# Reordering of the prologue and tail across the Scalar, Vector and Tensor engines, with the gate-logit matmuls interleaved into the first query projection

A Trainium2 kernel in raw Bass, reviewed for correctness before it was run.

## The reference

~~~python
import jax, jax.numpy as jnp
from jax import lax
import numpy as np
D_MODEL = 1024
BATCH = 1
SEQ = 512
DEPTH = 2
N_A_LAYERS = DEPTH // 2
N_B_LAYERS = DEPTH - N_A_LAYERS
EXPAND = 2
D_INNER = EXPAND * D_MODEL
RMS_EPS = 1e-6
GLA_HEADS = 4
GLA_DK = D_MODEL // 2
GLA_DK_HEAD = GLA_DK // GLA_HEADS
GLA_DV_HEAD = D_INNER // GLA_HEADS
GLA_GATE_RANK = 16
GLA_GATE_TAU = 16.0
GLA_CHUNK = 64
A_IN = 2 * GLA_DK + 2 * D_INNER + GLA_GATE_RANK
DIL_GROUPS = ((128, 1), (512, 4), (2048, 16))
N_GROUPS = len(DIL_GROUPS)
DIL_HEADS = 16
DIL_HEAD_DIM = D_INNER // DIL_HEADS
DIL_BLOCK = 128
ALIBI_MAX_EXP = 8.0
B_IN = N_GROUPS * D_INNER + D_INNER
KV_OUT = 2 * N_GROUPS * D_INNER
kernel_name = "yoco_gla_dilated_alibi_hybrid"
def rmsnorm(x, g):
    xf = x.astype(jnp.float32)
    y = xf * lax.rsqrt(jnp.mean(xf * xf, axis=-1, keepdims=True) + RMS_EPS)
    return (y * g.astype(jnp.float32)).astype(x.dtype)
def gla_mixer(h, w_in, w_gate_up, b_gate, g_out, w_out):
    B, S, _ = h.shape
    H, dk, dv, C = GLA_HEADS, GLA_DK_HEAD, GLA_DV_HEAD, GLA_CHUNK
    n = S // C
    proj = h @ w_in
    q, k, v, z, lr = jnp.split(proj, [GLA_DK, 2 * GLA_DK, 2 * GLA_DK + D_INNER, 2 * GLA_DK + 2 * D_INNER], axis=-1)
    log_a = jax.nn.log_sigmoid((lr @ w_gate_up + b_gate).astype(jnp.float32)) / GLA_GATE_TAU
    def chunks(t, d):
        return t.astype(jnp.float32).reshape(B, n, C, H, d).transpose(1, 0, 3, 2, 4)
    qc = chunks(q, dk) * (dk ** -0.5)
    kc, vc, gc = chunks(k, dk), chunks(v, dv), chunks(log_a, dk)
    causal = jnp.tril(jnp.ones((C, C), dtype=bool))
    def step(state, inp):
        qi, ki, vi, gi = inp
        b = jnp.cumsum(gi, axis=2)
        o_inter = jnp.einsum('bhtk,bhkv->bhtv', qi * jnp.exp(b), state)
        diff = b[:, :, :, None, :] - b[:, :, None, :, :]
        decay = jnp.exp(jnp.where(causal[None, None, :, :, None], diff, -jnp.inf))
        attn = jnp.einsum('bhtk,bhsk,bhtsk->bhts', qi, ki, decay)
        o_intra = jnp.einsum('bhts,bhsv->bhtv', attn, vi)
        b_last = b[:, :, -1:, :]
        k_dec = ki * jnp.exp(b_last - b)
        new_state = jnp.exp(b_last[:, :, 0, :])[..., None] * state + jnp.einsum('bhsk,bhsv->bhkv', k_dec, vi)
        return new_state, o_inter + o_intra
    state0 = jnp.zeros((B, H, dk, dv), jnp.float32)
    _, o = lax.scan(step, state0, (qc, kc, vc, gc))
    o = o.transpose(1, 0, 3, 2, 4).reshape(B, S, H, dv)
    o = o * lax.rsqrt(jnp.mean(o * o, axis=-1, keepdims=True) + RMS_EPS) * g_out.astype(jnp.float32)
    o = o.reshape(B, S, D_INNER) * jax.nn.silu(z.astype(jnp.float32))
    return o.astype(h.dtype) @ w_out
def dilated_group(q, k, v, slopes, window, dilation):
    B, S, H, Dh = q.shape
    d = dilation
    n_steps = window // d
    L = S // d
    blk = DIL_BLOCK
    nb = -(-L // blk)
    Lp = nb * blk
    def to_sub(t):
        t = t.astype(jnp.float32).reshape(B, L, d, H, Dh).transpose(0, 2, 1, 3, 4).reshape(B * d, L, H, Dh)
        return jnp.pad(t, ((0, 0), (0, Lp - L), (0, 0), (0, 0)))
    qs, ks, vs = to_sub(q), to_sub(k), to_sub(v)
    qb = qs.reshape(B * d, nb, blk, H, Dh)
    def band(t):
        tp = jnp.pad(t, ((0, 0), (blk, 0), (0, 0), (0, 0)))
        prev = tp[:, :Lp].reshape(B * d, nb, blk, H, Dh)
        return jnp.concatenate([prev, t.reshape(B * d, nb, blk, H, Dh)], axis=2)
    kb, vb = band(ks), band(vs)
    s = jnp.einsum('znqhd,znkhd->znhqk', qb, kb) * (Dh ** -0.5)
    qi = jnp.arange(blk)[:, None]
    ki = jnp.arange(2 * blk)[None, :]
    delta = qi + blk - ki
    key_pos = jnp.arange(nb)[:, None, None] * blk - blk + ki[None]
    valid = (delta >= 0)[None] & (delta <= n_steps)[None] & (key_pos >= 0)
    bias = -slopes[:, None, None] * (delta * d).astype(jnp.float32)[None]
    s = jnp.where(valid[None, :, None], s + bias[None, None], -jnp.inf)
    m = jnp.max(s, axis=-1, keepdims=True)
    p = jnp.exp(s - m)
    l = jnp.sum(p, axis=-1, keepdims=True)
    o = jnp.einsum('znhqk,znkhd->znhqd', p, vb) / l
    lse = (m + jnp.log(l))[..., 0]
    o = o.transpose(0, 1, 3, 2, 4).reshape(B * d, Lp, H, Dh)[:, :L]
    o = o.reshape(B, d, L, H, Dh).transpose(0, 2, 1, 3, 4).reshape(B, S, H, Dh)
    lse = lse.transpose(0, 1, 3, 2).reshape(B * d, Lp, H)[:, :L]
    lse = lse.reshape(B, d, L, H).transpose(0, 2, 1, 3).reshape(B, S, H)
    return o, lse
def dilated_mixer(h, w_in, k_shared, v_shared, w_out):
    B, S, _ = h.shape
    proj = h @ w_in
    qs = proj[..., :N_GROUPS * D_INNER].reshape(B, S, N_GROUPS, DIL_HEADS, DIL_HEAD_DIM)
    z = proj[..., N_GROUPS * D_INNER:]
    n_all = N_GROUPS * DIL_HEADS
    slopes = (2.0 ** (-ALIBI_MAX_EXP * (jnp.arange(n_all, dtype=jnp.float32) + 1.0) / n_all)).reshape(N_GROUPS, DIL_HEADS)
    outs, lses = [], []
    for g, (window, dilation) in enumerate(DIL_GROUPS):
        o_g, lse_g = dilated_group(qs[:, :, g], k_shared[:, :, g], v_shared[:, :, g], slopes[g], window, dilation)
        outs.append(o_g)
        lses.append(lse_g)
    wts = jax.nn.softmax(jnp.stack(lses, axis=0), axis=0)
    o = jnp.sum(wts[..., None] * jnp.stack(outs, axis=0), axis=0)
    o = o.reshape(B, S, D_INNER) * jax.nn.silu(z.astype(jnp.float32))
    return o.astype(h.dtype) @ w_out
def setup_inputs(seed: int = 0) -> dict:
    key = jax.random.key(seed)
    ks = jax.random.split(key, 14)
    f32 = jnp.float32
    nrm = lambda k, shape, fan: jax.random.normal(k, shape, f32) * (fan ** -0.5)
    return {
        "x": jax.random.normal(ks[0], (BATCH, SEQ, D_MODEL), f32),
        "a_norm": 1.0 + 0.02 * jax.random.normal(ks[1], (N_A_LAYERS, D_MODEL), f32),
        "a_w_in": nrm(ks[2], (N_A_LAYERS, D_MODEL, A_IN), D_MODEL),
        "a_w_gate_up": nrm(ks[3], (N_A_LAYERS, GLA_GATE_RANK, GLA_DK), GLA_GATE_RANK),
        "a_b_gate": 0.1 * jax.random.normal(ks[4], (N_A_LAYERS, GLA_DK), f32),
        "a_g_out": 1.0 + 0.02 * jax.random.normal(ks[5], (N_A_LAYERS, GLA_DV_HEAD), f32),
        "a_w_out": nrm(ks[6], (N_A_LAYERS, D_INNER, D_MODEL), D_INNER),
        "kv_norm": 1.0 + 0.02 * jax.random.normal(ks[7], (D_MODEL,), f32),
        "w_kv": nrm(ks[8], (D_MODEL, KV_OUT), D_MODEL),
        "b_norm": 1.0 + 0.02 * jax.random.normal(ks[9], (N_B_LAYERS, D_MODEL), f32),
        "b_w_in": nrm(ks[10], (N_B_LAYERS, D_MODEL, B_IN), D_MODEL),
        "b_w_out": nrm(ks[11], (N_B_LAYERS, D_INNER, D_MODEL), D_INNER),
        "final_norm": 1.0 + 0.02 * jax.random.normal(ks[12], (D_MODEL,), f32),
    }
def reference(x, a_norm, a_w_in, a_w_gate_up, a_b_gate, a_g_out, a_w_out, kv_norm, w_kv, b_norm, b_w_in, b_w_out, final_norm):
    B, S, _ = x.shape
    k_shared = None
    v_shared = None
    for i in range(DEPTH):
        if i < N_A_LAYERS:
            h = rmsnorm(x, a_norm[i])
            x = x + gla_mixer(h, a_w_in[i], a_w_gate_up[i], a_b_gate[i], a_g_out[i], a_w_out[i])
            if i == N_A_LAYERS - 1:
                kv = (rmsnorm(x, kv_norm) @ w_kv).reshape(B, S, 2, N_GROUPS, DIL_HEADS, DIL_HEAD_DIM)
                k_shared, v_shared = kv[:, :, 0], kv[:, :, 1]
        else:
            j = i - N_A_LAYERS
            h = rmsnorm(x, b_norm[j])
            x = x + dilated_mixer(h, b_w_in[j], k_shared, v_shared, b_w_out[j])
    return rmsnorm(x, final_norm)
_drawn_inputs = setup_inputs
def setup_inputs(seed=0):
    import zlib
    import numpy as np
    out = dict(_drawn_inputs(seed))
    spreads = {}
    factors = {'a_g_out': 5.243, 'kv_norm': 8.0, 'b_norm': 8.0, 'final_norm': 2.889}
    for name, (base, spread) in spreads.items():
        noise = np.random.default_rng([zlib.crc32(name.encode()), seed]).standard_normal(out[name].shape)
        drawn = base * np.exp(spread * noise) if base else spread * noise
        out[name] = __import__('jax').numpy.asarray(drawn.astype(out[name].dtype))
    for name, factor in factors.items():
        out[name] = (out[name] * factor).astype(out[name].dtype)
    return out
~~~

## The kernel before

This version passed the check below.

Parts that the change does not touch are left out, as marked.

~~~python
import concourse.bass as bass
from concourse import mybir
from contextlib import ExitStack
FP = mybir.dt.float32
FR = mybir.dt.float32r
I32 = mybir.dt.int32
ALU = mybir.AluOpType
ACT = mybir.ActivationFunctionType
AX = mybir.AxisListType
P = 128
SEQ, DM, DI = 512, 1024, 2048
NB = SEQ // P
KC = DM // P
EPS = 1e-6
GH, DV, RANK = 4, 512, 16
QK_SCALE = 128.0 ** -0.5
VCOL, ZCOL, LRCOL = DM, DM + DI, DM + 2 * DI
HEADS, GROUPS = 16, 3
UW = 256
UE = KC * UW
LEVELS = (64, 32, 16, 8, 4, 2, 1)
NL = len(LEVELS)
BATCHES = HEADS // 2
C_ID, C_TRI, C_DIST, C_MASK = 0, 128, 256, 768
C_SLOPE = C_MASK + 8 * 128
C_END = C_SLOPE + HEADS
G_A, G_KV, G_B, G_OUT = 0, 8, 16, 24
PJ_PRO, AT_PRO = ["A", None] * 2, ["D"] * 13 + ["A"] * 4
PJ_HEAD, AT_HEAD = ["D"] * 8 + ["A", None] * 2 + ["D"] * 16 + [None] * 0, ["D"] * 18 + [None] * 2
PJ_LAST = ["D"] * 24
AT_MID = ["D"] * 8
PJ_FIRST, AT_FIRST = ["A"] * 18 + ["D"] * 2, ["D"] * 8
PJ_BATCH, AT_BATCH = ["A"] * 6 + ["D"] * 8 + ["A"] * 12 + ["D"] * 2, ["A", "D"] * 6 + ["D"] * 8
RSQ = 12
ALL_D, BY_BATCH = ["D"] * 4, ["A", "A", "D", "D"]
# ... lines 36 to 40 left out
PER_HEAD = dict(dv=RSQ + 3, lvd=NL, lve=NL + 1, lvq=NL, bh=1, at_hi=2, ats=1, qd=1, sq=4, vh=4, th=4, oth=4, og=4, g2=2)
PER_BATCH = dict(dv=9, zt=2, nb=1, ex=1, nrm=1)
PRO = adds(PJ_PRO, AT_PRO, [1, 1], dv=2 * RSQ)
HEAD = adds(PJ_HEAD, AT_HEAD, [2, 2, 2, 2, 1, 1, 8, 8], **PER_HEAD)
LAST = adds(PJ_LAST, AT_HEAD, [2, 2, 2, 2, 8, 8], **PER_HEAD)
MID = adds([], AT_MID, [], dv=2 * RSQ)
FIRST = adds(PJ_FIRST, AT_FIRST, [2] * 9 + [1, 1], **PER_BATCH)
BATCH = adds(PJ_BATCH, AT_BATCH, [2] * 3 + [8] + [2] * 6 + [1, 1], og2=2, ob=2, ot2=2, **PER_BATCH)
TAIL = adds(["D"] * 8, AT_BATCH[:12], [8], dv=2 * RSQ)
# ... lines 50 to 64 left out
B_PRO = {"pj_fd": 4}
B_HEAD = after(B_PRO, PRO)
B_LAST = after(B_HEAD, HEAD, GH - 1)
B_MID = after(B_LAST, LAST)
B_FIRST = after(B_MID, MID)
B_BATCH = after(B_FIRST, FIRST)
B_FINAL = after(B_BATCH, BATCH, BATCHES - 2)
B_TAIL = after(B_FINAL, BATCH)
def trunk(nc, x, a_w_in, w_gate_up, a_w_out, w_kv, b_w_in, b_w_out, gains, final_norm, consts, out):
    ctx = ExitStack()
    with ctx:
        def sb(name, shape, dt=FP):
            return ctx.enter_context(nc.sbuf_tensor(name, shape, dt))
        def sem(name):
            return ctx.enter_context(nc.semaphore(name))
# ... lines 80 to 139 left out
        PJ = [ctx.enter_context(nc.psum_tensor(f"PJ{i}", [P, 512], FP)) for i in range(4)]
        AT = [ctx.enter_context(nc.psum_tensor(f"AT{i}", [P, 512], FP)) for i in range(4)]
# ... lines 142 to 164 left out
        def out_unit(w, row, g):
            return (w[:, bass.ds(row, 2), :], 2, DM, g)
        def v_a(h, u):
            return in_unit(w_a, h * DV + (VCOL + u * UW), UW, G_A)
        def z_a(h, u):
# ... lines 170 to 183 left out
        FIRST_QK = [qk_a(0, 0), qk_a(0, 1)]
        LAST_OUT = out_unit(o_b, HEADS - 2, None)
        def unit_view(t, unit):
            _, k, cols, _ = unit
            return t[:, 0:k * cols].rearrange("p (k c) -> p k c", k=k)
        def turns(eng, lo, hi, before, per, body):
            with eng.Fori(0, hi - lo) as i:
                body(i + lo, Span(before, per, i))
        block = ctx.enter_context(nc.Block())
        @block.sync
        def _(sp):
# ... lines 195 to 200 left out
            for b in range(NB):
                sp.dma_start(x1[:, b, :], x[b * P:(b + 1) * P, :]).then_inc(x_in[b], 16)
                if b == 0:
                    sp.dma_start(cst[:, 0:C_DIST], consts[:, 0:C_DIST]).then_inc(c_in, 16)
            sp.dma_start(gain[:, :], gains).then_inc(lr_in, 16)
            sp.dma_start(raw_lr[:, :, :], w_a[:, :, LRCOL:LRCOL + RANK]).then_inc(lr_in, 16)
            sp.dma_start(wup[0:RANK + 1, :], w_gate_up).then_inc(lr_in, 16)
            c = Span(B_PRO, PRO)
            for k, unit in enumerate(FIRST_QK):
# ... lines 210 to 230 left out
        def _(pool):
            pool.memset(lrT[0:32, :], 1.0).then_inc(ones_set, 1)
            def head(h, c):
                pool.wait_ge(bh_done, c("bh", 1))
# ... lines 235 to 244 left out
            head(GH - 1, Span(B_LAST, LAST))
            c = Span(B_TAIL, TAIL)
            pool.wait_ge(fn_in, 16)
            for b in range(NB):
# ... lines 249 to 251 left out
        def _(act):
            def hi(c, k, unit):
                slot = c.parity("unit", k, 2)
                u = c("unit", k)
# ... lines 256 to 260 left out
                for m in range(2):
                    if unit[3] is None:
                        nc.scalar.activation(dst[:, m, :], src[:, m, :], ACT.Copy).then_inc(hi_done, 1)
                        continue
                    for j in range(m * half, (m + 1) * half):
                        ins = nc.scalar.activation(dst[:, j, :], src[:, j, :], ACT.Copy,
                                                   scale=gain[:, unit[3] + j:unit[3] + j + 1])
                    ins.then_inc(hi_done, 1)
# ... lines 269 to 278 left out
            def transposed(c, done):
                for k in range(KC):
                    act.wait_ge(at_full, c("at_full", k + 1))
                    nc.scalar.activation(hT[0][:, k, :], AT[c.parity("at_slots", k, 4)][:, :],
                                         ACT.Copy).then_inc(ht_hi, 1)
            def normalised(c):
                for b in (0, 1, 3):
                    act.wait_ge(dv, c("dv", RSQ * (1 + b // 2)))
                    nc.scalar.activation(big[:, b, :], x1[:, b, :], ACT.Copy, scale=rstd[:, b:b + 1]).then_inc(xn_a, 1)
            c = Span(B_PRO, PRO)
            squares(x1, 0)
            normalised(c)
            act.wait_ge(lr_in, 48)
            for j in range(KC):
                ins = nc.scalar.activation(lr_w[0][:, j, :], raw_lr[:, j, :], ACT.Copy, scale=gain[:, j:j + 1])
            ins.then_inc(lr_hi, 1)
            transposed(c, 0)
            hi(c, 0, FIRST_QK[0])
            hi(c, 1, FIRST_QK[1])
            hi(c, 2, v_a(0, 0))
            for b in range(NB):
                act.wait_ge(u_abs, b + 1)
                nc.scalar.activation(gate[:, b, :], gate[:, b, :], ACT.Exp, scale=-1.0).then_inc(u_exp, 1)
            for b in range(NB):
                act.wait_ge(u_exp, b + 1)
                nc.scalar.activation(lgate[:, b, :], gate[:, b, :], ACT.Ln, bias=1.0).then_inc(u_ln, 1)
            for h in range(GH):
                act.wait_ge(at_full, KC + 6 + h)
                nc.scalar.activation(bT[:, h, :], AT[(KC + 5 + h) % 4][:, :], ACT.Copy).then_inc(at_fa, 1)
            def q_or_k(c, i, tile, pj_index):
                act.wait_ge(pj_full, c("pj_full", pj_index + 1))
                nc.scalar.activation(qk[:, i, :], PJ[tile % 4][:, :], ACT.Copy,
                                     scale=QK_SCALE if i == 0 else 1.0).then_inc(pj_fa, 1)
            for i in range(2):
                q_or_k(c, i, 2 * i, i)
            def head(h, c, last=False, nxt=None):
                units = head_units(h, last) + [nxt(h)]
                b = bh[:, :].rearrange("p (n t) -> p n t", t=P)
                def value_hi(u):
                    for i in range(2):
                        t = 2 * u + i
                        act.wait_ge(pj_full, c("pj_full", t + 1))
                        nc.scalar.activation(vr[0][:, 2 * i:2 * i + 2, u * UW:(u + 1) * UW],
                                             PJ[t % 4][:, :].rearrange("p (s c) -> p s c", s=2),
                                             ACT.Copy).then_inc(vh, 1)
                def tanh(u, i):
                    t = 4 + 2 * u + i
                    act.wait_ge(pj_full, c("pj_full", t + 1))
                    if u:
                        act.wait_ge(pj_fd, c("pj_fd", t - 1))
                        act.wait_ge(head_sq, c("sq", 4))
# ... lines 330 to 334 left out
                def oT_hi(i):
                    act.wait_ge(at_full, c("at_full", NL + 8 + i))
                    nc.scalar.activation(oT[0][:, i, :], AT[c.parity("at_slots", NL + 7 + i, 4)][:, :],
                                         ACT.Copy).then_inc(oth, 1)
                def exps(lo, up):
                    for i in range(lo, up):
                        act.wait_ge(lvd, c("lvd", i + 1))
                        nc.scalar.activation(ee[:, i % 2, :], ee[:, i % 2, :], ACT.Exp).then_inc(lve, 1)
                act.wait_ge(at_fa, c("at_fa", 0))
                w = c("lvq", 0)
                if not isinstance(w, int) or w:
                    act.wait_ge(lvd, c("lvd", 0))
                nc.scalar.activation(bh[:, :].unsqueeze(1), bT[:, bass.ds(h, 1), :], ACT.Copy).then_inc(bh_done, 1)
                exps(0, 2)
                hi(c, 1, units[1])
                exps(2, 4)
                value_hi(0)
                hi(c, 2, units[2])
                exps(4, 6)
                nc.scalar.activation(e1[:, :, :], b[:, 1:4, :], ACT.Exp)
# ... lines 355 to 359 left out
                value_hi(1)
                hi(c, 3, units[3])
                act.wait_ge(at_fd, c("at_fd", NL + 1))
                nc.scalar.activation(at[0][:, 0:4, :], atd[:, :, :], ACT.Copy).then_inc(at_hi, 1)
                for i in range(2):
                    act.wait_ge(at_full, c("at_full", NL + 2 + i))
# ... lines 366 to 403 left out
            def batch(n, c, first=False, nxt=None):
                units = batch_units(n, first) + [nxt]
                def copy(tile, dst, src=None):
                    act.wait_ge(pj_full, c("pj_full", tile + 1))
                    bank = PJ[tile % 4][:, :]
                    nc.scalar.activation(dst, bank if src is None else src(bank), ACT.Copy).then_inc(pj_fa, 1)
                def heads(tile, dst, order):
                    for j in range(2):
                        if order == "tokens":
# ... lines 413 to 416 left out
                        else:
                            copy(tile + j, dst[:, j, :].rearrange("p (r j) -> p r j", r=4),
                                 lambda t: t.rearrange("p (j r) -> p r j", r=4))
                def value(g, tile, i):
                    copy(tile + i, vv[g][:, 2 * i:2 * i + 2, :], lambda t: t.rearrange("p (s c) -> p s c", s=2))
                def values(g, tile):
                    value(g, tile, 0)
                    value(g, tile, 1)
                hi(c, 1, units[1])
                if not first:
                    for t in range(0, 8, 2):
                        act.wait_ge(at_full, c("at_full", t + 1))
                        nc.scalar.activation(pT[:, 4 * t:4 * t + 4, :].rearrange("p a b -> p (a b)"),
                                             AT[c.parity("at_slots", t, 4)][:, :], ACT.Copy).then_inc(at_fa, 1)
                heads(0, qT[0], "blocks")
                hi(c, 2, units[2])
# ... lines 433 to 468 left out
            def attended_act(c):
                for j in range(2):
                    act.wait_ge(at_full, c("at_full", 9 + 2 * j))
                    nc.scalar.activation(o_sum[:, j, :].rearrange("p (b i r) -> p b r i", b=NB, r=4),
                                         AT[c.parity("at_slots", 8 + 2 * j, 4)][:, :].rearrange(
                                             "p (b r i) -> p b r i", b=NB, r=4), ACT.Copy).then_inc(at_fa, 1)
                for j in range(2):
                    act.wait_ge(og2, c("og2", j + 1))
                    nc.scalar.activation(oT2[0][:, j, :], o_sum[:, j, :], ACT.Copy).then_inc(ob, 1)
            batch(0, Span(B_FIRST, FIRST), True, batch_units(1, False)[0])
            turns(act, 1, BATCHES - 1, B_BATCH, BATCH,
# ... lines 480 to 482 left out
            for t in range(0, 8, 2):
                act.wait_ge(at_full, c("at_full", t + 1))
                nc.scalar.activation(pT[:, 4 * t:4 * t + 4, :].rearrange("p a b -> p (a b)"),
                                     AT[c.parity("at_slots", t, 4)][:, :], ACT.Copy).then_inc(at_fa, 1)
            attended_act(c)
            squares(x1, 2 * NB, c("pj_fd", 8))
            for b in (1, 3):
                act.wait_ge(dv, c("dv", RSQ * (1 + b // 2)))
                act.wait_ge(xg_done, b + 1)
                nc.scalar.activation(xg[:, b, :], xg[:, b, :], ACT.Copy, scale=rstd[:, b:b + 1]).then_inc(y_done[b], 1)
        @block.vector
        def _(dve):
# ... lines 495 to 540 left out
            def transposed_lo(c, done):
                for k in range(KC):
                    dve.wait_ge(ht_hi, done + k + 1)
                    nc.vector.tensor_tensor(hT[1][:, k, :], AT[c.parity("at_slots", k, 4)][:, :],
                                            hT[0][:, k, :].bitcast(FP), ALU.subtract).then_inc(at_fd, 1)
            nc.vector.memset(tick, 0.0).then_inc(pj_fd, 4)
            c = Span(B_PRO, PRO)
            dve.wait_ge(sq_done, NB - 2)
            root_steps(c, 0, DM, slice(0, 2))
            normalised(c, NB)
            dve.wait_ge(lr_hi, 1)
            for j in range(KC):
                ins = nc.vector.scalar_tensor_tensor(out=lr_w[1][:, j, :], in0=raw_lr[:, j, :], scalar=gain[:, j:j + 1],
                                                     in1=lr_w[0].bitcast(FP)[:, j, :], op0=ALU.mult, op1=ALU.subtract)
            ins.then_inc(lr_split, 1)
            transposed_lo(c, 0)
            lo(c, 0, FIRST_QK[0])
            lo(c, 1, FIRST_QK[1])
            dve.wait_ge(at_full, KC + 1)
            dve.wait_ge(ones_set, 1)
            nc.vector.tensor_copy(lrT[0:RANK, :], AT[KC % 4][0:RANK, :]).then_inc(at_fd, 1)
            for b in range(NB):
                dve.wait_ge(at_full, KC + 2 + b)
                t = AT[(KC + 1 + b) % 4]
                nc.vector.tensor_scalar(gate[:, b, :].bitcast(I32), t[:, :].bitcast(I32), 0x7FFFFFFF, None,
                                        ALU.bitwise_and).then_inc(u_abs, 1)
            lo(c, 2, v_a(0, 0))
            for b in range(NB):
                dve.wait_ge(u_ln, b + 1)
                nc.vector.scalar_tensor_tensor(out=lgate[:, b, :], in0=AT[(KC + 1 + b) % 4][:, :], scalar=0.0,
                                               in1=lgate[:, b, :], op0=ALU.min, op1=ALU.subtract).then_inc(at_fd, 1)
            def add_out(c, tile, count, first=0, end=8):
                for t in range(first, end):
                    dve.wait_ge(pj_full, c("pj_full", count + t + 1))
                    o = x1[:, t // 2, (t % 2) * 512:(t % 2) * 512 + 512]
                    nc.vector.tensor_tensor(o, PJ[(tile + t) % 4][:, :], o, ALU.add).then_inc(pj_fd, 1)
            def head(h, c, last=False, nxt=None):
                units = head_units(h, last) + [nxt(h)]
                def value_lo(u):
                    for i in range(2):
                        t = 2 * u + i
                        dve.wait_ge(vh, c("vh", t + 1))
# ... lines 583 to 599 left out
                def oT_lo(i):
                    dve.wait_ge(oth, c("oth", i + 1))
                    nc.vector.tensor_tensor(oT[1][:, i, :], AT[c.parity("at_slots", NL + 7 + i, 4)][:, :],
                                            oT[0].bitcast(FP)[:, i, :], ALU.subtract).then_inc(at_fd, 1)
                def decay(i):
# ... lines 605 to 612 left out
                def keep(i):
# ... lines 614 to 625 left out
                    L = LEVELS[i]
# ... lines 627 to 633 left out
                nc.vector.memset(atd[:, :, :], 0.0).then_inc(dv, 1)
                dve.wait_ge(pj_fa, c("pj_fa", 0))
                decay(0)
                decay(1)
# ... lines 638 to 667 left out
                for i in range(2):
                    w = slice(4 + 3 * i, 7 + 3 * i)
                    nc.vector.tensor_tensor(at[1][:, w, :].rearrange("p a b -> p (a b)"),
                                            AT[c.parity("at_slots", NL + 1 + i, 4)][:, 0:384],
                                            at[0][:, w, :].bitcast(FP).rearrange("p a b -> p (a b)"),
                                            ALU.subtract).then_inc(at_fd, 1)
# ... lines 674 to 679 left out
                link(c, 2 + RSQ, v.tensor_scalar(rstd, rstd, 0.5, None, ALU.mult))
                o_tiles = [AT[c.parity("at_slots", NL + 3 + i, 4)] for i in range(NB)]
                for i in range(NB):
                    nc.vector.scalar_tensor_tensor(out=gate[:, i, 0:UW], in0=o_tiles[i][:, 0:UW],
# ... lines 684 to 699 left out
                else:
                    gated(1)
                    lo(c, 5, units[5])
                    lo(c, 6, units[6])
                    for i in range(4):
                        oT_lo(i)
                    lo(c, 7, units[7])
                    add_out(c, 12, 10)
                tile, count, k = (16, 16, 6) if last else (20, 18, 8)
                add_out(c, tile, count, 0, 2)
                lo(c, k, units[k], (0,))
                add_out(c, tile, count, 2, 4)
                lo(c, k, units[k], (1,))
                if not last:
                    add_out(c, tile, count, 4, 8)
            dve.wait_ge(m_in, 16)
            turns(dve, 0, GH - 1, B_HEAD, HEAD, lambda h, c: head(h, c, nxt=lambda h: v_a(h + 1, 0)))
            head(GH - 1, Span(B_LAST, LAST), True, nxt=lambda h: batch_units(0, True)[0])
            c = Span(B_MID, MID)
            add_last(c, -8, 2 * NB)
            normalised(c, 2 * NB)
            transposed_lo(c, KC)
            def swap(c, k, dst, src):
                for a in range(4):
                    for b in range(4):
                        ins = nc.vector.tensor_copy(dst[32 * a:32 * a + 32, :, b], src[32 * b:32 * b + 32, :, a])
                link(c, k, ins)
            def attended(c):
                for j in range(2):
                    dve.wait_ge(at_fa, c("at_fa", 5 + j))
                    dve.wait_ge(at_full, c("at_full", 10 + 2 * j))
                    o = o_sum[:, j, :]
                    by_class = o.rearrange("p (j r) -> p r j", r=4)
                    nc.vector.tensor_tensor(by_class, AT[c.parity("at_slots", 9 + 2 * j, 4)][:, :].rearrange(
                        "p (r j) -> p r j", r=4), by_class, ALU.add).then_inc(at_fd, 1)
                    dve.wait_ge(at_fd, c("at_fd", 5 + j))
# ... lines 736 to 741 left out
            def batch(n, c, first=False, nxt=None, final=False):
                units = batch_units(n, first) + [nxt]
                a0 = 0 if first else 12
                def bias0():
                    for j in range(2):
                        sl = slopes(n, j)
                        t0, t1 = (AT[c.parity("at_slots", a0 + 2 * j + i, 4)] for i in range(2))
                        d = cst[:, C_DIST:C_DIST + 256]
                        dve.wait_ge(at_full, c("at_full", a0 + 2 * j + 1))
# ... lines 751 to 759 left out
                def bias12(g):
                    for j in range(2):
# ... lines 762 to 764 left out
                        nc.vector.scalar_tensor_tensor(
                            out=s12[j][:, :, 128 * (g - 1):128 * g], in0=d.unsqueeze(1).to_broadcast([P, 4, 128]),
                            scalar=slopes(n, j), in1=AT[c.parity("at_slots", t, 4)][:, :].rearrange("p (r k) -> p r k", r=4),
                            op0=ALU.mult, op1=ALU.add).then_inc(at_fd, 1)
                lo(c, 1, units[1])
# ... lines 770 to 806 left out
                link(c, 5, v.tensor_tensor(lsum[:, 0], lsum[:, 0], xch[:, 0], ALU.add))
                swap(c, 6, lsum[:, 1], lsum[:, 0])
                link(c, 7, v.tensor_scalar(lsum[:, :, :, :], lsum[:, :, :, :], 2.0, None, ALU.mult))
                link(c, 8, v.reciprocal(rinv[:, :, :, :], lsum[:, :, :, :]))
                lo(c, k + 7, units[k + 7])
                gate_of(0)
                if not final:
                    lo(c, k + 8, units[k + 8])
                for j in range(2):
                    for b in range(NB):
                        w = slice(max(256 * b - 128, 0), 256 * b + 128)
                        v.tensor_scalar(s0[:, j, w], s0[:, j, w], rinv[:, 0, j, b:b + 1], None, ALU.mult)
                        ins = v.tensor_scalar(s12[j][:, b, :], s12[j][:, b, :], rinv[:, 1, j, b:b + 1], None, ALU.mult)
                ins.then_inc(nrm_done, 1)
                gate_of(1)
                if final:
                    lo(c, k + 8, units[k + 8])
            def slopes(n, j):
                return cst[:, bass.ds(n * 2 + (C_SLOPE + j), 1)]
            def probs_out(c):
                for t in range(1, 8, 2):
                    w = 512 if t < 7 else 256
                    dve.wait_ge(at_full, c("at_full", t + 1))
                    nc.vector.tensor_copy(pT[:, 4 * t:4 * t + w // P, :].rearrange("p a b -> p (a b)"),
                                          AT[c.parity("at_slots", t, 4)][:, 0:w]).then_inc(at_fd, 1)
            batch(0, Span(B_FIRST, FIRST), True, batch_units(1, False)[0])
            turns(dve, 1, BATCHES - 1, B_BATCH, BATCH,
                  lambda n, c: batch(n, c, nxt=batch_units(n + 1, False)[0]))
            batch(BATCHES - 1, Span(B_FINAL, BATCH), nxt=LAST_OUT, final=True)
            c = Span(B_TAIL, TAIL)
            probs_out(c)
            attended(c)
            add_out(c, 0, 0, 0, 4)
            add_last(c, 0, 3 * NB)
            for b in (0, 2):
                if b:
                    dve.wait_ge(sq_done, 3 * NB)
                    root_steps(c, RSQ, DM, slice(2, 4))
                dve.wait_ge(xg_done, b + 1)
                nc.vector.tensor_scalar(xg[:, b, :], xg[:, b, :], rstd[:, b:b + 1], None, ALU.mult).then_inc(y_done[b], 1)
        @block.tensor
        def _(pe):
            def ring(c, plan, name, t, banks, fa, fd, fan, fdn, tail):
                p = t - 4
                while p >= 0 and plan[p] is None:
                    p -= 4
                for who, s, sn in (("A", fa, fan), ("D", fd, fdn)):
# ... lines 854 to 863 left out
                return banks[c.parity(name, t, 4)]
            def pj(c, plan, t):
                tail = BY_BATCH if c.before.get("nb", 0) else ALL_D
                return ring(c, plan, "pj_slots", t, PJ, pj_fa, pj_fd, "pj_fa", "pj_fd", tail)
            def att(c, plan, t):
                return ring(c, plan, "at_slots", t, AT, at_fa, at_fd, "at_fa", "at_fd", None)
            def product(out_ap, stat_, mov, start, stop):
                for i, (a, b) in enumerate(((0, 0), (0, 1), (1, 0))):
                    ins = nc.tensor.matmul(out_ap, stat_[a], mov[b], start=start and i == 0, stop=stop and i == 2)
                return ins
            def weights(c, k, unit):
                slot = c.parity("unit", k, 2)
                return [unit_view(t[slot], unit) for t in (whi, wlo)]
            def split(c, k, m):
                pe.wait_ge(lo_done, c("halves", 2 * k + m + 1))
            def features_out(c, plan, k, unit, tile, parts=None):
                w = weights(c, k, unit)
                for m in range(unit[2] // P):
                    o = pj(c, plan, tile + m)
                    for kk in range(KC):
                        if m == 0 and kk % (KC // 2) == 0:
                            split(c, k, kk // (KC // 2))
                        if m == 0 and parts is not None:
                            pe.wait_ge(at_fd, parts + kk + 1)
                        ins = product(o[:, :], [x_[:, kk, m * P:(m + 1) * P] for x_ in w],
                                      [t[:, kk, :] for t in hT], kk == 0, kk == KC - 1)
                    ins.then_inc(pj_full, 1)
                return ins
            def tokens_out(c, plan, k, unit, tile, pick, midway=None):
                w = weights(c, k, unit)
                for s in range(NB):
                    if s % 2 == 0:
                        o = pj(c, plan, tile + s // 2)
                    for kk in range(KC):
                        if s == 0 and kk % (KC // 2) == 0:
                            split(c, k, kk // (KC // 2))
                        ins = product(o[:, (s % 2) * UW:(s % 2 + 1) * UW], [pick(t, kk, s) for t in hT],
                                      [x_[:, kk, :] for x_ in w], kk == 0, kk == KC - 1)
                    if s % 2 == 1:
                        ins.then_inc(pj_full, 1)
                    if s == 1 and midway:
                        midway()
            def out_proj(c, plan, k, unit, tile, o_parts, c0, midway=None):
                w = weights(c, k, unit)
                for t in range(8):
                    s, nh = t // 2, t % 2
                    o = pj(c, plan, tile + t)
                    for cc in range(2):
                        if t == 0:
# ... lines 913 to 916 left out
                    if t == 3 and midway:
                        midway()
            def block_of(t, kk, s):
                return t[:, kk, s * P:(s + 1) * P]
            def class_of(t, kk, s):
                return t[:, kk, s:SEQ:4]
            def rows_transposed(c, plan, turn):
                def turned_rows(k, blocks):
                    for b in blocks:
                        ins = nc.tensor.transpose(AT[c.parity("at_slots", k, 4)][:, b * P:(b + 1) * P],
                                                  big[:, b, k * P:(k + 1) * P], ident)
                    return ins
                for k in range(4):
                    att(c, plan, k)
                pe.wait_ge(xn_a, 3 * turn + 2)
                for k in range(4):
                    turned_rows(k, (0, 1))
                pe.wait_ge(xn_a, 3 * turn + 3)
                pe.wait_ge(xn_d, turn + 1)
                for k in range(KC):
                    if k >= 4:
                        att(c, plan, k)
                    turned_rows(k, (2, 3) if k < 4 else range(NB)).then_inc(at_full, 1)
            c = Span(B_PRO, PRO)
            pe.wait_ge(c_in, 16)
            rows_transposed(c, AT_PRO, 0)
            pe.wait_ge(lr_split, 1)
            o = att(c, AT_PRO, KC)
            for kk in range(KC):
                pe.wait_ge(at_fd, kk + 1)
                ins = product(o[0:RANK, :], [t[:, kk, :] for t in lr_w], [t[:, kk, :] for t in hT], kk == 0, kk == KC - 1)
            ins.then_inc(at_full, 1)
            features_out(c, PJ_PRO, 0, FIRST_QK[0], 0)
            pe.wait_ge(at_fd, KC + 1)
            pe.wait_ge(lr_in, 48)
            for b in range(NB):
                o = att(c, AT_PRO, KC + 1 + b)
                nc.tensor.matmul(o[:, :], lrT[0:RANK + 1, b * P:(b + 1) * P], wup[0:RANK + 1, :],
                                 start=True, stop=True).then_inc(at_full, 1)
            features_out(c, PJ_PRO, 1, FIRST_QK[1], 2)
            pe.wait_ge(at_fd, KC + 5)
            for h in range(GH):
                o = att(c, AT_PRO, KC + 5 + h)
                for b in range(NB):
                    ins = nc.tensor.matmul(o[:, b * P:(b + 1) * P], lgate[:, b, h * P:(h + 1) * P], tri,
                                           start=True, stop=True)
                ins.then_inc(at_full, 1)
            def head(h, c, last=False):
                units = head_units(h, last)
                plan = PJ_LAST if last else PJ_HEAD
                def level(i):
                    o = att(c, AT_HEAD, i)
                    if i < NL:
                        pe.wait_ge(lvq, c("lvq", i + 1))
                    for b in range(NB):
                        w = slice(b * P, (b + 1) * P)
                        if i < NL:
                            d = qkd[:, i % 2, w]
                            q = d.rearrange("p (n u l) -> p n u l", u=2, l=LEVELS[i])[:, :, 1, :]
                            ins = nc.tensor.matmul(o[:, b * 64:b * 64 + 64].rearrange("p (n l) -> p n l", l=LEVELS[i]),
                                                   d, q, start=True, stop=True)
                        else:
                            ins = nc.tensor.matmul(o[:, w], qk[:, 1, w], qk[:, 0, w], start=True, stop=True)
                    ins.then_inc(at_full, 1)
                def last_levels():
                    level(NL - 1)
                    level(NL)
                    pe.wait_ge(qd_done, c("qd", 1))
                    o = att(c, AT_HEAD, NL + 1)
                    nc.tensor.matmul(o[:, 0:128], kd[:, 0, :], qd[:, 0, :], start=True, stop=True)
                    nc.tensor.matmul(o[:, 128:384], kd[:, 3, :], qd[:, 1:3, :].rearrange("p a b -> p (a b)"),
                                     start=True, stop=True).then_inc(at_full, 1)
                    o = att(c, AT_HEAD, NL + 2)
                    nc.tensor.matmul(o[:, 0:256], kd[:, 1, :], qd[:, 1:3, :].rearrange("p a b -> p (a b)"),
                                     start=True, stop=True)
                    nc.tensor.matmul(o[:, 256:384], kd[:, 2, :], qd[:, 3, :], start=True, stop=True).then_inc(at_full, 1)
                def turn(i):
                    if i < 2:
                        pe.wait_ge(og, c("og", 4))
                    else:
                        pe.wait_ge(g2, c("g2", 2))
                    o = att(c, AT_HEAD, NL + 7 + i)
                    for b in range(NB):
                        ins = nc.tensor.transpose(o[:, b * P:(b + 1) * P], gate[:, b, i * P:(i + 1) * P], ident)
                    ins.then_inc(at_full, 1)
                pe.wait_ge(pj_fa, c("pj_fa", 0))
                tokens_out(c, plan, 0, units[0], 0, block_of, lambda: level(0))
                level(1)
                level(2)
                tokens_out(c, plan, 1, units[1], 2, block_of, lambda: level(3))
                level(4)
                level(5)
                tokens_out(c, plan, 2, units[2], 4, block_of, last_levels)
                pe.wait_ge(ats, c("ats", 1))
                pe.wait_ge(at_fd, c("at_fd", NL + 3))
                pe.wait_ge(pj_fd, c("pj_fd", 4))
                between = {(0, 1): 4, (0, 2): 5, (0, 3): 6, (1, 2): 7, (1, 3): 8, (2, 3): 9}
                for i in range(NB):
                    o = att(c, AT_HEAD, NL + 3 + i)
                    for j in range(i + 1):
                        k = i if j == i else between[j, i]
# ... lines 1018 to 1026 left out
                tokens_out(c, plan, 3, units[3], 6, block_of)
                features_out(c, plan, 4, units[4], 8)
                for i in range(4):
                    turn(i)
                features_out(c, plan, 5, units[5], 10)
                pe.wait_ge(at_fd, c("at_fd", NL + 11))
                out_proj(c, plan, 6, units[6], 12, oT, 0)
                out_proj(c, plan, 7, units[7], 20, oT, 2)
            turns(pe, 0, GH - 1, B_HEAD, HEAD, head)
            head(GH - 1, Span(B_LAST, LAST), True)
            rows_transposed(Span(B_MID, MID), AT_MID, 1)
            def turned(c, plan):
                blocks = []
# ... lines 1040 to 1043 left out
                for t in range(8):
                    o = att(c, plan, t)
                    for i, p in enumerate(blocks[4 * t:4 * t + 4]):
                        ins = nc.tensor.transpose(o[:, i * P:(i + 1) * P], p, ident)
                    ins.then_inc(at_full, 1)
            def attend(c, plan):
                pe.wait_ge(at_fa, c("at_fa", 4))
                pe.wait_ge(at_fd, c("at_fd", 4))
                for j in range(2):
# ... lines 1053 to 1067 left out
            def batch(n, c, first=False):
# ... lines 1069 to 1071 left out
                def scores(g):
                    q, k = qT[g % 2], kT[g % 2]
                    pe.wait_ge(pj_fa, c("pj_fa", 4 * g + 4))
                    for j in range(2):
                        if g == 0:
# ... lines 1077 to 1144 left out
def kernel(x, a_norm, a_w_in, a_w_gate_up, a_b_gate, a_g_out, a_w_out, kv_norm, w_kv, b_norm, b_w_in, b_w_out,
# ... lines 1146 to 1155 left out
    aps = [nc.dram_tensor(f"in_{n}", v.shape, mybir.dt.from_np(v.dtype), kind="ExternalInput").ap() for n, v in a.items()]
    o = nc.dram_tensor("out_y", (SEQ, DM), FP, kind="ExternalOutput").ap()
# ... lines 1158 to 1161 left out
~~~

## The change

The change shortens the critical path at both ends of the kernel. The gate-logit matmuls now run between the K steps of the first query projection, so the Exp/Ln gate chain starts earlier. The splitting of the first value weights moves behind that chain, and the q and k evacuations come before the `bT` copies. The low half of the last output weights is made after the first tail probability copies, and a wait at the start of each head on the Tensor engine is dropped.

~~~diff
--- before.py
+++ after.py
@@ -294,24 +294,24 @@
             ins.then_inc(lr_hi, 1)
             transposed(c, 0)
             hi(c, 0, FIRST_QK[0])
             hi(c, 1, FIRST_QK[1])
-            hi(c, 2, v_a(0, 0))
             for b in range(NB):
                 act.wait_ge(u_abs, b + 1)
                 nc.scalar.activation(gate[:, b, :], gate[:, b, :], ACT.Exp, scale=-1.0).then_inc(u_exp, 1)
             for b in range(NB):
                 act.wait_ge(u_exp, b + 1)
                 nc.scalar.activation(lgate[:, b, :], gate[:, b, :], ACT.Ln, bias=1.0).then_inc(u_ln, 1)
-            for h in range(GH):
-                act.wait_ge(at_full, KC + 6 + h)
-                nc.scalar.activation(bT[:, h, :], AT[(KC + 5 + h) % 4][:, :], ACT.Copy).then_inc(at_fa, 1)
             def q_or_k(c, i, tile, pj_index):
                 act.wait_ge(pj_full, c("pj_full", pj_index + 1))
                 nc.scalar.activation(qk[:, i, :], PJ[tile % 4][:, :], ACT.Copy,
                                      scale=QK_SCALE if i == 0 else 1.0).then_inc(pj_fa, 1)
+            hi(c, 2, v_a(0, 0))
             for i in range(2):
                 q_or_k(c, i, 2 * i, i)
+            for h in range(GH):
+                act.wait_ge(at_full, KC + 6 + h)
+                nc.scalar.activation(bT[:, h, :], AT[(KC + 5 + h) % 4][:, :], ACT.Copy).then_inc(at_fa, 1)
             def head(h, c, last=False, nxt=None):
                 units = head_units(h, last) + [nxt(h)]
                 b = bh[:, :].rearrange("p (n t) -> p n t", t=P)
                 def value_hi(u):
@@ -563,9 +563,8 @@
                 dve.wait_ge(at_full, KC + 2 + b)
                 t = AT[(KC + 1 + b) % 4]
                 nc.vector.tensor_scalar(gate[:, b, :].bitcast(I32), t[:, :].bitcast(I32), 0x7FFFFFFF, None,
                                         ALU.bitwise_and).then_inc(u_abs, 1)
-            lo(c, 2, v_a(0, 0))
             for b in range(NB):
                 dve.wait_ge(u_ln, b + 1)
                 nc.vector.scalar_tensor_tensor(out=lgate[:, b, :], in0=AT[(KC + 1 + b) % 4][:, :], scalar=0.0,
                                                in1=lgate[:, b, :], op0=ALU.min, op1=ALU.subtract).then_inc(at_fd, 1)
@@ -711,8 +710,9 @@
                 add_out(c, tile, count, 2, 4)
                 lo(c, k, units[k], (1,))
                 if not last:
                     add_out(c, tile, count, 4, 8)
+            lo(c, 2, v_a(0, 0))
             dve.wait_ge(m_in, 16)
             turns(dve, 0, GH - 1, B_HEAD, HEAD, lambda h, c: head(h, c, nxt=lambda h: v_a(h + 1, 0)))
             head(GH - 1, Span(B_LAST, LAST), True, nxt=lambda h: batch_units(0, True)[0])
             c = Span(B_MID, MID)
@@ -818,10 +818,8 @@
                         v.tensor_scalar(s0[:, j, w], s0[:, j, w], rinv[:, 0, j, b:b + 1], None, ALU.mult)
                         ins = v.tensor_scalar(s12[j][:, b, :], s12[j][:, b, :], rinv[:, 1, j, b:b + 1], None, ALU.mult)
                 ins.then_inc(nrm_done, 1)
                 gate_of(1)
-                if final:
-                    lo(c, k + 8, units[k + 8])
             def slopes(n, j):
                 return cst[:, bass.ds(n * 2 + (C_SLOPE + j), 1)]
             def probs_out(c):
                 for t in range(1, 8, 2):
@@ -834,8 +832,9 @@
                   lambda n, c: batch(n, c, nxt=batch_units(n + 1, False)[0]))
             batch(BATCHES - 1, Span(B_FINAL, BATCH), nxt=LAST_OUT, final=True)
             c = Span(B_TAIL, TAIL)
             probs_out(c)
+            lo(Span(B_FINAL, BATCH), BATCH["unit"], LAST_OUT)
             attended(c)
             add_out(c, 0, 0, 0, 4)
             add_last(c, 0, 3 * NB)
             for b in (0, 2):
@@ -875,9 +874,9 @@
                 slot = c.parity("unit", k, 2)
                 return [unit_view(t[slot], unit) for t in (whi, wlo)]
             def split(c, k, m):
                 pe.wait_ge(lo_done, c("halves", 2 * k + m + 1))
-            def features_out(c, plan, k, unit, tile, parts=None):
+            def features_out(c, plan, k, unit, tile, parts=None, beside=None):
                 w = weights(c, k, unit)
                 for m in range(unit[2] // P):
                     o = pj(c, plan, tile + m)
                     for kk in range(KC):
@@ -886,10 +885,11 @@
                         if m == 0 and parts is not None:
                             pe.wait_ge(at_fd, parts + kk + 1)
                         ins = product(o[:, :], [x_[:, kk, m * P:(m + 1) * P] for x_ in w],
                                       [t[:, kk, :] for t in hT], kk == 0, kk == KC - 1)
+                        if beside:
+                            beside(kk)
                     ins.then_inc(pj_full, 1)
-                return ins
             def tokens_out(c, plan, k, unit, tile, pick, midway=None):
                 w = weights(c, k, unit)
                 for s in range(NB):
                     if s % 2 == 0:
@@ -945,15 +945,18 @@
             for kk in range(KC):
                 pe.wait_ge(at_fd, kk + 1)
                 ins = product(o[0:RANK, :], [t[:, kk, :] for t in lr_w], [t[:, kk, :] for t in hT], kk == 0, kk == KC - 1)
             ins.then_inc(at_full, 1)
-            features_out(c, PJ_PRO, 0, FIRST_QK[0], 0)
-            pe.wait_ge(at_fd, KC + 1)
-            pe.wait_ge(lr_in, 48)
-            for b in range(NB):
-                o = att(c, AT_PRO, KC + 1 + b)
-                nc.tensor.matmul(o[:, :], lrT[0:RANK + 1, b * P:(b + 1) * P], wup[0:RANK + 1, :],
-                                 start=True, stop=True).then_inc(at_full, 1)
+            def gate_logits(kk):
+                b = kk - 3
+                if b == 0:
+                    pe.wait_ge(at_fd, KC + 1)
+                    pe.wait_ge(lr_in, 48)
+                if 0 <= b < NB:
+                    o = att(c, AT_PRO, KC + 1 + b)
+                    nc.tensor.matmul(o[:, :], lrT[0:RANK + 1, b * P:(b + 1) * P], wup[0:RANK + 1, :],
+                                     start=True, stop=True).then_inc(at_full, 1)
+            features_out(c, PJ_PRO, 0, FIRST_QK[0], 0, beside=gate_logits)
             features_out(c, PJ_PRO, 1, FIRST_QK[1], 2)
             pe.wait_ge(at_fd, KC + 5)
             for h in range(GH):
                 o = att(c, AT_PRO, KC + 5 + h)
@@ -998,9 +1001,8 @@
                     o = att(c, AT_HEAD, NL + 7 + i)
                     for b in range(NB):
                         ins = nc.tensor.transpose(o[:, b * P:(b + 1) * P], gate[:, b, i * P:(i + 1) * P], ident)
                     ins.then_inc(at_full, 1)
-                pe.wait_ge(pj_fa, c("pj_fa", 0))
                 tokens_out(c, plan, 0, units[0], 0, block_of, lambda: level(0))
                 level(1)
                 level(2)
                 tokens_out(c, plan, 1, units[1], 2, block_of, lambda: level(3))
~~~

## The check

The check is the build for the chip, then a run in the instruction-level simulator with its race detector on. The run must end, and the outputs must be finite and agree with the reference within bounds. The ways it can end:

A. it passes
B. a data race: two accesses to the same memory (SBUF, PSUM or DRAM) that nothing orders, a PSUM bank conflict among them
C. a semaphore race: a wait that different increments can meet, or an increment or clear that is not ordered with a wait and can change what the wait sees
D. deadlock or hang: instructions wait on each other for ever, whether the build finds the cycle, the simulator stops, or the run times out
E. NaN or inf turns up in an output or on the way
F. wrong values: finite, but they differ from the reference by more than the check allows
G. a read of memory that was never written or still holds another tile's data, or an access out of bounds
H. the build refuses the kernel: no space, an operand or instruction that the hardware rules do not allow, or a check of the builder such as low-precision accumulation
I. the chip stops the program with an error

## The review, before the run

**Interleaved gate logits.** `beside(kk)` runs once per `m`, so two `m` trips would issue the logits twice. `q_or_k(c, i, 2 * i, i)` waits for one `pj_full` per unit, and `PRO` is built with `[1, 1]`. The unit is therefore 128 columns wide with one trip, and kk 3..6 gives b 0..3 once each.
- `at_full` keeps its order: 8 transposes, lr as the 9th, logits 10 to 13, `bT` 14 to 17.
- The logits open AT[1], AT[2], AT[3], AT[0] while the projection accumulates in PJ[0]. By the Trainium skill's PSUM page, a first matmul clears written-bits only in its own bank, so the partial sum survives.
- `ins` in `features_out` is local, and `beside(7)` emits nothing.

**Deadlock.** PE now stops inside unit 0 for `at_fd >= KC + 1`. That needs DVE's `lo(c, 1)` and so ACT's `hi(c, 1)`, which uses the other weight slot. Neither appears to need unit 0 finished. `hi(c, 2)` reuses unit 0's slot, but it now sits behind Exp and Ln, whose inputs PE supplies during unit 0. No cycle is visible.

**Moved splits.** `lo(c, 2, ...)` still uses the prologue span, since `c` is not rebound before it. At the end, `BATCH["unit"]` should be 12, the index of `nxt`, with the same span as before. `probs_out` needs only PE transposes, which precede the last projection. The order of `lo` calls does not change.

**`return ins` removed.** The visible callers ignore it; the hidden batch code is a small risk.

**The removed wait `pe.wait_ge(pj_fa, c("pj_fa", 0))`.** It could protect two things.

1. The data in `qk`. PE reads it in `level(NL)`, after `lvq` waits. DVE waits on `pj_fa` before `decay(0)`, so the `lvq` chain should cover this.

2. The PSUM banks. For later heads the wait is redundant. Tiles 12 and 14 of the preceding head reuse the banks of tiles 8 and 10, which are "A" in `PJ_HEAD`, so PE has already waited for both copies.

Head 0 differs. `PJ_PRO` is `["A", None] * 2`, so PJ[0] and PJ[2] are released by ACT through `pj_fa`. The head's ring uses `ALL_D`, which claims that DVE released all four. `B_PRO = {"pj_fd": 4}` and the `tick` memset satisfy those DVE waits in advance. If the ring waits only for the owner named in the tail, tile 0 of head 0 gets a wait on `pj_fd` that is already met and none on `pj_fa`.

The other orderings into that tile do not help:
- The first product waits for `split(c, 0, 0)`, the first half of `lo(c, 2)`. That follows only the first half of `hi(c, 2)` on ACT.
- ACT issues `q_or_k(0)`, which reads PJ[0], after both halves of `hi(c, 2)`. Even the second `lo_done` says nothing about it.
- The `at_fd` waits before the `bT` matmuls follow Ln, which is earlier on ACT.
- The first `lvq` wait is in `level(0)`, called midway, after both token blocks have been written into PJ[0].

PE can thus write PJ[0] for the first value tile while ACT may still be reading q from it, with no semaphore between them. PJ[1] had no earlier reader in the prologue, and PJ[2] is reached only after the `lvq` waits. PJ[0] is the exposed bank. Likely timing puts the two close together, and an ordering-based detector reports the pair even if they do not overlap.

The doubt is the hidden body of `ring`. If it waits for all earlier "A" releases whatever the tail says, the removed line was redundant and the version passes. The `ALL_D` list and the prepaid `pj_fd` suggest a wait for the named owner only.

**Least trusted place:** the start of `head` on PE for head 0, tile 0.

Numerics do not change: the same operations run on the same operands.

Chances: A 0.33, B 0.56, C 0.02, D 0.03, E 0.005, F 0.02, G 0.01, H 0.02, I 0.005.

Forecast: B

## The result

The version failed with a data race.

~~~text
PsumBankConflict: PSUM bank conflict (core 0): PE WRITE(PJ0) and the earlier Activation READ(PJ0) both use PSUM bank 0, partitions 0-31, and nothing orders them: the earlier instruction is Activation instruction #56 and engine PE is only synchronized with Activation instructions through #51. Two engines may not access one 2048-byte PSUM bank within the same 32-partition quadrant at the same time, reads included and whether or not their bytes overlap (here partitions 0-127 on Activation and 0-127 on PE): the bank is one single-ported RAM per partition and the hardware does not arbitrate. On trn2 the NEFF runs to completion and NRT reports TRAINIUM_NC_ERROR_TYPE_PSUM_COLLISION (NRT_EXEC_COMPLETED_WITH_ERR, code 1004), a colliding read can return corrupted data and a colliding Activation or DVE write is mostly dropped; measured for every pairing of a PE write, an Activation read or write and a DVE read or write in one block, clean across quadrants and across banks. Order the two with a semaphore wait, or put them on different banks. (neuron-cc's scheduler fences such pairs, in a pass concourse does not run; Tile serializes the accesses to each PSUM bank.)
Prior Instruction I-476 : ACT Activation wait:S[pj_full]>=1 out=[dt.float32@arena_set+2048:[[13824, 128], [1, 512]]] in=[dt.float32@PJ0_set:[[512, 128], [1, 512]], 0, 0.08838834764831845, 0] func=ActivationFunctionType.Copy  update:S[pj_fa]++1
Current Instruction I-3631 :  PE Matmult wait:S[lo_done]>=R[PE_tmp_3628] out=[dt.float32@PJ0_set:[[512, 128], [1, 256]]] in=[dt.float32r@whi0_set:[[2048, 128], [1, 256]], dt.float32r@hT_hi_set:[[4096, 128], [1, 128]]] start_tensor_calc=True stop_tensor_calc=False tile_size=(128, 128) tile_position=(0, 0) 
~~~

## The repair

A later version passed the same check. Against the failing version:

~~~diff
--- before.py
+++ after.py
@@ -996,18 +996,19 @@
                 def turn(i):
                     if i < 2:
                         pe.wait_ge(og, c("og", 4))
                     else:
                         pe.wait_ge(g2, c("g2", 2))
                     o = att(c, AT_HEAD, NL + 7 + i)
                     for b in range(NB):
                         ins = nc.tensor.transpose(o[:, b * P:(b + 1) * P], gate[:, b, i * P:(i + 1) * P], ident)
                     ins.then_inc(at_full, 1)
+                pe.wait_ge(pj_fa, c("pj_fa", 0))
                 tokens_out(c, plan, 0, units[0], 0, block_of, lambda: level(0))
                 level(1)
                 level(2)
                 tokens_out(c, plan, 1, units[1], 2, block_of, lambda: level(3))
                 level(4)
                 level(5)
                 tokens_out(c, plan, 2, units[2], 4, block_of, last_levels)
                 pe.wait_ge(ats, c("ats", 1))
                 pe.wait_ge(at_fd, c("at_fd", NL + 3))
~~~

## Why

The fault is the deletion, at the start of the Tensor engine's `head`, of

`pe.wait_ge(pj_fa, c("pj_fa", 0))`

**The reader.** `features_out(c, PJ_PRO, 0, FIRST_QK[0], 0, ...)` accumulates q in PJ[0]. The Scalar engine empties that bank in `q_or_k(c, i, 2 * i, i)` with i = 0. The message's prior instruction matches: it waits for `S[pj_full]>=1`, scales by 0.0883, which is `QK_SCALE`, reads PJ0, and increments `pj_fa`.

**The writer.** The current instruction matches the first matmul of `tokens_out(c, plan, 0, units[0], 0, ...)`. It has 256 output columns in PJ0, a 128-column stationary slice of `hT_hi`, weights in `whi0`, and `start_tensor_calc=True`. Its `lo_done` target is held in a register, as one would expect inside the `Fori` of `turns`. The trip is h = 0, because PE is still synchronised only through an early Scalar instruction.

**What orders them.** Before tile 0, PE passes `ring` and then `split(c, 0, 0)`. The body of `ring` is not printed. The head's list is `ALL_D`, while PJ[0] was last read by "A" according to `PJ_PRO = ["A", None] * 2`. The Vector count is prepaid by `nc.vector.memset(tick, 0.0).then_inc(pj_fd, 4)`. The message shows that whatever `ring` waits for does not cover the q copy.

`split(c, 0, 0)` waits for the first half of `lo(c, 2, ...)`, which depends on the first half of `hi(c, 2, v_a(0, 0))`. On the Scalar engine the second half of that `hi` and then the q copy come later. If `half` is 4, the second half holds 4 activations. The first half then ends at #51, the second is #52 to #55, and the q copy is #56. Those are the two numbers in the message.

The first `lvq` wait should bring in (the lines that raise `lvq` are not printed) the Vector engine's `dve.wait_ge(pj_fa, c("pj_fa", 0))`. It sits in `level(0)`, called after s = 1, when both column blocks of PJ[0] have already been written.

**The repair.** One line comes back, ahead of the first `tokens_out`. `c("pj_fa", 0)` is the span's base count, so for head 0 it stands for the prologue's two Scalar releases, the q and the k copy. PE therefore starts tile 0 only after both reads have completed. This is a true ordering edge and cures the conflict.

For heads 1 to 3 the line looks redundant. Tiles 12 and 14 of the preceding head reuse the banks of tiles 8 and 10, which `PJ_HEAD` marks "A".

**What has nothing to do with it.** The repair leaves every other part of the change in place and passes. That clears the interleaved `gate_logits`, the moved `hi`, `lo` and `bT` copies, the late `LAST_OUT` split and the removed `return ins`. In the old order the q copy also came after `hi(c, 2, ...)`, and later still, behind the `bT` copies. Deleting the wait alone should have raised the same conflict there (not run).

**Not settled.** The message names one conflict, so it does not show whether the k copy out of PJ[2] would have stayed ordered through `lvq` without the wait (not run). Nor does it show how far apart the two accesses were in time.

## On a chip

Yes, if the two accesses overlap in time: the tool message and the Trainium skill's page "PSUM — Partial Sum Buffer" both say the hardware does not arbitrate, the run ends with status 1004, and a colliding read can return wrong data, here q for head 0. Even without an exact overlap, nothing in the code shown stops PE from overwriting q before the copy has read it. How often the overlap would occur on a chip is not shown.

## The review in hindsight

The review named the exact pair and chose the right letter. The deciding step was to ask what the removed wait had protected, and to treat head 0 apart from later heads: `PJ_PRO` gives PJ[0] to the Scalar engine, while the head's ring uses `ALL_D` with a prepaid `pj_fd`.

It then closed the other paths one by one. The sentence "That follows only the first half of `hi(c, 2)` on ACT" is what the tool reports as synchronisation through #51. The remark that `lvq` is first waited for after PJ[0] is written closed the last path.

Its remaining doubt, the body of `ring`, concerned lines not printed, and it said so. A small gap is that it did not say whether the reordering mattered. The printed old order puts the q copy after `hi(c, 2, v_a(0, 0))` as well, so the deleted wait could have been identified as probably sufficient alone (not run).

## What to carry to other kernels

When a wait is removed as redundant inside a loop, check the first trip separately: the buffers' last users there belong to the code before the loop, and a ring's assumed owner or a prepaid semaphore may not match them. A wait on a later engine step covers a bank only if it comes before the waiting engine's next access to that bank, read or write. Reaching half of another engine's earlier work orders nothing that the engine issues after that half.
